# A change to a kernel

A Trainium2 kernel in Tile. Each change is traced through the code before it is run; then its result is given, and at the end why.

## The reference

~~~python
import jax, jax.numpy as jnp
from jax import lax
import numpy as np
D_MODEL = 1024
BATCH = 1
SEQ = 2048
DEPTH = 1
GRID_W = 64
HEAD_DIM = 64
A_HEADS = D_MODEL // (2 * HEAD_DIM)
A_KV_HEADS = A_HEADS // 4
A_WINDOW = 128
A_BLOCK = 128
B_HEADS = D_MODEL // (2 * HEAD_DIM)
B_KH_MAX = 8
B_KW = 16
D_FF = 4 * D_MODEL
EPS = 1e-6
A_WIDTH = A_HEADS * HEAD_DIM
A_KV_WIDTH = A_KV_HEADS * HEAD_DIM
B_WIDTH = B_HEADS * HEAD_DIM
IN_WIDTH = A_WIDTH + 2 * A_KV_WIDTH + 3 * B_WIDTH + 2 * D_MODEL
kernel_name = "hybrid_window_gqa_natten_gated_encoder"
def rms_norm(x, g):
    xf = x.astype(jnp.float32)
    var = jnp.mean(xf * xf, axis=-1, keepdims=True)
    return (xf * lax.rsqrt(var + EPS)).astype(x.dtype) * g
def alibi_slopes(n):
    return 2.0 ** (-8.0 * jnp.arange(1, n + 1, dtype=jnp.float32) / n)
def windowed_gqa(q, k, v, sink):
    b, s, _, d = q.shape
    nb = s // A_BLOCK
    grp = A_HEADS // A_KV_HEADS
    qb = q.reshape(b, nb, A_BLOCK, A_KV_HEADS, grp, d)
    pad = ((0, 0), (A_BLOCK, A_BLOCK), (0, 0), (0, 0))
    kp = jnp.pad(k, pad)
    vp = jnp.pad(v, pad)
    slopes = alibi_slopes(A_HEADS).reshape(A_KV_HEADS, grp)
    sink_f = sink.astype(jnp.float32).reshape(A_KV_HEADS, grp)
    scale = d ** -0.5
    def block(i):
        qi = qb[:, i]
        ki = lax.dynamic_slice_in_dim(kp, i * A_BLOCK, 3 * A_BLOCK, axis=1)
        vi = lax.dynamic_slice_in_dim(vp, i * A_BLOCK, 3 * A_BLOCK, axis=1)
        q_pos = i * A_BLOCK + jnp.arange(A_BLOCK)
        k_pos = (i - 1) * A_BLOCK + jnp.arange(3 * A_BLOCK)
        dist = jnp.abs(q_pos[:, None] - k_pos[None, :])
        valid = (dist <= A_WINDOW) & (k_pos[None, :] >= 0) & (k_pos[None, :] < s)
        sc = jnp.einsum('bqkgd,bskd->bkgqs', qi, ki).astype(jnp.float32) * scale
        sc = sc - slopes[:, :, None, None] * dist.astype(jnp.float32)
        sc = jnp.where(valid, sc, -jnp.inf)
        sink_col = jnp.broadcast_to(sink_f[None, :, :, None, None], sc.shape[:-1] + (1,))
        p = jax.nn.softmax(jnp.concatenate([sc, sink_col], axis=-1), axis=-1)[..., :-1]
        return jnp.einsum('bkgqs,bskd->bqkgd', p.astype(v.dtype), vi)
    out = lax.map(block, jnp.arange(nb))
    return jnp.moveaxis(out, 0, 1).reshape(b, s, A_WIDTH)
def neighborhood_attn(q, k, v, rpb):
    b, s, h, d = q.shape
    rows = s // GRID_W
    kh = min(B_KH_MAX, rows)
    qg = q.reshape(b, rows, GRID_W, h, d)
    kg = k.reshape(b, rows, GRID_W, h, d)
    vg = v.reshape(b, rows, GRID_W, h, d)
    cols = jnp.arange(GRID_W)
    col_start = jnp.clip(cols - B_KW // 2, 0, GRID_W - B_KW)
    col_idx = col_start[:, None] + jnp.arange(B_KW)[None, :]
    dc = col_idx - cols[:, None] + (B_KW - 1)
    rpb_f = rpb.astype(jnp.float32)
    scale = d ** -0.5
    def row(r):
        r0 = jnp.clip(r - kh // 2, 0, rows - kh)
        kr = lax.dynamic_slice_in_dim(kg, r0, kh, axis=1)
        vr = lax.dynamic_slice_in_dim(vg, r0, kh, axis=1)
        kn = kr[:, :, col_idx]
        vn = vr[:, :, col_idx]
        qr = lax.dynamic_index_in_dim(qg, r, axis=1, keepdims=False)
        sc = jnp.einsum('bchd,brckhd->bhcrk', qr, kn).astype(jnp.float32) * scale
        dr = r0 + jnp.arange(kh) - r + (B_KH_MAX - 1)
        bias = rpb_f[:, dr[:, None, None], dc[None, :, :]]
        sc = sc + jnp.transpose(bias, (0, 2, 1, 3))[None]
        p = jax.nn.softmax(sc.reshape(b, h, GRID_W, kh * B_KW), axis=-1)
        p = p.reshape(b, h, GRID_W, kh, B_KW).astype(v.dtype)
        return jnp.einsum('bhcrk,brckhd->bchd', p, vn)
    out = lax.map(row, jnp.arange(rows))
    return jnp.moveaxis(out, 0, 1).reshape(b, s, B_WIDTH)
def setup_inputs(seed: int = 0) -> dict:
    key = jax.random.key(seed)
    ks = jax.random.split(key, 14)
    f32 = jnp.float32
    def nrm(k, shape, scale):
        return jax.random.normal(k, shape, f32) * scale
    return {
        "x": nrm(ks[0], (BATCH, SEQ, D_MODEL), 1.0),
        "norm_mix": 1.0 + nrm(ks[1], (DEPTH, D_MODEL), 0.02),
        "w_in": nrm(ks[2], (DEPTH, D_MODEL, IN_WIDTH), D_MODEL ** -0.5),
        "b_gate": nrm(ks[3], (DEPTH, 2 * D_MODEL), 0.01),
        "sink": nrm(ks[4], (DEPTH, A_HEADS), 0.5),
        "rpb": nrm(ks[5], (DEPTH, B_HEADS, 2 * B_KH_MAX - 1, 2 * B_KW - 1), 0.1),
        "w_proj_a": nrm(ks[6], (DEPTH, A_WIDTH, D_MODEL), A_WIDTH ** -0.5),
        "w_proj_b": nrm(ks[7], (DEPTH, B_WIDTH, D_MODEL), B_WIDTH ** -0.5),
        "w_out": nrm(ks[8], (DEPTH, D_MODEL, D_MODEL), D_MODEL ** -0.5),
        "norm_mlp": 1.0 + nrm(ks[9], (DEPTH, D_MODEL), 0.02),
        "w_up": nrm(ks[10], (DEPTH, D_MODEL, D_FF), D_MODEL ** -0.5),
        "w_down": nrm(ks[11], (DEPTH, D_FF, D_MODEL), D_FF ** -0.5),
        "norm_final": 1.0 + nrm(ks[12], (D_MODEL,), 0.02),
    }
def reference(x, norm_mix, w_in, b_gate, sink, rpb, w_proj_a, w_proj_b, w_out,
              norm_mlp, w_up, w_down, norm_final):
    b, s, _ = x.shape
    sizes = [A_WIDTH, A_KV_WIDTH, A_KV_WIDTH, B_WIDTH, B_WIDTH, B_WIDTH, D_MODEL, D_MODEL]
    offsets = [int(o) for o in np.cumsum(sizes)[:-1]]
    for l in range(DEPTH):
        h = rms_norm(x, norm_mix[l])
        z = h @ w_in[l]
        q_a, k_a, v_a, q_b, k_b, v_b, g_a, g_b = jnp.split(z, offsets, axis=-1)
        y_a = windowed_gqa(q_a.reshape(b, s, A_HEADS, HEAD_DIM),
                           k_a.reshape(b, s, A_KV_HEADS, HEAD_DIM),
                           v_a.reshape(b, s, A_KV_HEADS, HEAD_DIM), sink[l])
        y_b = neighborhood_attn(q_b.reshape(b, s, B_HEADS, HEAD_DIM),
                                k_b.reshape(b, s, B_HEADS, HEAD_DIM),
                                v_b.reshape(b, s, B_HEADS, HEAD_DIM), rpb[l])
        gates = jax.nn.sigmoid((jnp.concatenate([g_a, g_b], axis=-1) + b_gate[l])
                               .astype(jnp.float32)).astype(x.dtype)
        merged = (gates[..., :D_MODEL] * (y_a @ w_proj_a[l])
                  + gates[..., D_MODEL:] * (y_b @ w_proj_b[l]))
        x = x + merged @ w_out[l]
        h2 = rms_norm(x, norm_mlp[l])
        x = x + jnp.square(jax.nn.relu(h2 @ w_up[l])) @ w_down[l]
    return rms_norm(x, norm_final)
_drawn_inputs = setup_inputs
def setup_inputs(seed=0):
    import zlib
    import numpy as np
    out = dict(_drawn_inputs(seed))
    spreads = {}
    factors = {'norm_mix': 8.0,
     'b_gate': 39.19,
     'sink': 8.0,
     'rpb': 6.998,
     'norm_mlp': 9.203,
     'norm_final': 8.252}
    for name, (base, spread) in spreads.items():
        noise = np.random.default_rng([zlib.crc32(name.encode()), seed]).standard_normal(out[name].shape)
        drawn = base * np.exp(spread * noise) if base else spread * noise
        out[name] = __import__('jax').numpy.asarray(drawn.astype(out[name].dtype))
    for name, factor in factors.items():
        out[name] = (out[name] * factor).astype(out[name].dtype)
    return out
~~~

## The kernel

This version passes the check below. Parts that the changes do not touch are left out, as marked.

~~~python
from contextlib import ExitStack, nullcontext
import concourse.bass as bass
import concourse.tile as tile
from concourse import mybir
from concourse.masks import make_identity
from concourse._compat import with_exitstack
F32 = mybir.dt.float32
F32R = mybir.dt.float32r
AF = mybir.ActivationFunctionType
ALU = mybir.AluOpType
PSUM = bass.MemoryType.PSUM
DRAM = bass.MemoryType.DRAM
D = 1024
S = 2048
HD = 64
AH = 8
BH = 8
FF = 4096
EPS = 1e-6
P = 128
KC = D // P
NB = 4
BT = 512
# ... lines 24 to 26 left out
O_QA, O_KA, O_VA, O_QB, O_KB, O_VB, O_GA, O_GB = 0, 512, 640, 768, 1280, 1792, 2304, 3328
# ... lines 28 to 74 left out
def encoder_layer(ctx, tc, x, norm_mix, w_in, b_gate, sink, rpb, w_pa, w_pb, w_out,
                  norm_mlp, w_up, w_down, norm_final, dist_a, mask_b, out):
    nc = tc.nc
    V, A, G, PE, SY = nc.vector, nc.scalar, nc.gpsimd, nc.tensor, nc.sync
    def pool(name, side=None, space=None, stack=None):
        kw = {"reuse_waits": "tile"} if space is not DRAM else {}
# ... lines 81 to 87 left out
    cp = pool("cp", side="left")
    cr = pool("cr", side="right")
# ... lines 90 to 96 left out
    def T(pl, shape, dt, tag, bufs):
        n_t[0] += 1
        pl = pl[tag] if isinstance(pl, dict) else pl
        return pl.tile(shape, dt, tag=tag, bufs=bufs, name=f"{tag}_{n_t[0]}")
# ... lines 101 to 103 left out
    bg = cp.tile([P, 24], F32, name="bg")
    sink_t = cp.tile([P, AH], F32, name="sink_t")
    power = cr.tile([P, 1], F32, name="power")
    G.memset(power, -0.5)
    warm = cp.tile([P, 1], F32, name="warm")
    G.memset(warm, 1.0)
# ... lines 110 to 116 left out
    ks_a = [dp.tile([2, P, S // 2], F32, name=f"ks_a{m}") for m in range(2)]
    vs_a = [dp.tile([2, P, 8, P], F32, name=f"vs_a{m}") for m in range(2)]
    qs_b = [dp.tile([2, P, 4, 4, P], F32, name=f"qs_b{t}") for t in range(4)]
    ks_b = [dp.tile([2, P, S], F32, name=f"ks_b{t}") for t in range(4)]
# ... lines 121 to 125 left out
    y_a = [dp.tile([256, S], F32, name=f"y_a{g}") for g in range(2)]
    y_b = [dp.tile([P, S], F32, name=f"y_b{t}") for t in range(4)]
    x2d = [dp.tile([BT, D], F32, name=f"x2d{b}") for b in range(NB)]
    tabs = [dp.tile([BH, T_ROWS * w], F32, name=f"tab{n}") for n, w in enumerate((24, 32, 24))]
# ... lines 130 to 135 left out
    def split_weights(raw, hl, eng):
        A.copy(hl[:, 0], raw)
        eng.tensor_tensor(out=hl[:, 1], in0=raw, in1=hl[:, 0].bitcast(F32), op=ALU.subtract)
    def slice_of(parts):
        return split_slice(load_slice(parts), V)
    def load_slice(parts):
        raw = T(wp, [P, KC, P], F32, "raw", 3)
        at = 0
        for ap, n in parts:
# ... lines 145 to 147 left out
    def split_slice(raw, eng=G):
        hl = T(wp, [P, 2, KC, P], F32R, "whl", 2)
        split_weights(raw, hl, eng)
        return hl
    def cols(w, c, n=P):
        return w[:, c : c + n]
    def mm3(ps, lh, ll, rh, rl, first, last):
        PE.matmul(ps, lh, rh, start=first, stop=False)
        PE.matmul(ps, lh, rl, start=False, stop=False)
        PE.matmul(ps, ll, rh, start=False, stop=last)
    def feature_tile(ps, hl, pages):
        hi, lo = pages
        for k in range(KC):
            mm3(ps, hl[:, 0, k, :], hl[:, 1, k, :], hi[k // 4][:, k % 4, :], lo[k // 4][:, k % 4, :],
                k == 0, k == KC - 1)
    last_dma = [None]
    def load_tile(pl, tag, bufs, rows):
# ... lines 165 to 171 stand in the diff
            half = t[:, n * 512 : (n + 1) * 512]
            if n and other is not None:
                V.tensor_tensor_reduce(out=other(), in0=half, in1=half, scale=1.0 / D if mean else 1.0, scalar=0.0,
                                       op0=ALU.mult, op1=ALU.add, accum_out=st[:, 1:2])
                continue
            A.activation(junk, half, AF.Square, scale=float(D) ** -0.5 if mean else 1.0, accum_out=st[:, n : n + 1])
# ... lines 178 to 185 stand in the diff
                A.activation(t, t, AF.Copy, scale=rstd_of(pl, t, jp, True, small, other))
# ... lines 187 to 195 stand in the diff
            last_dma[0] = SY.dma_start(dv[a][:, 8 * g : 8 * g + 8], h3[32 * a : 32 * a + 32]).ins
    def by_token(c):
        return c.rearrange("p (t a c) -> p t a c", t=4, a=4)
    def by_place(c):
        return c.rearrange("p (a t c) -> p t a c", t=4, a=4)
    def turned(ps, tiles, k):
        for t in range(4):
            PE.transpose(ps[:, t * P : (t + 1) * P], tiles[t][:, k * P : (k + 1) * P], ident)
    def add(eng, out, a, b, op=ALU.add):
        return eng.tensor_tensor(out=out, in0=a, in1=b, op=op).ins
    rounded = [None]
    def split(src, hi, lo, eng):
        rounded[0] = A.copy(hi, src).ins
        return eng.tensor_tensor(out=lo, in0=src, in1=hi.bitcast(F32), op=ALU.subtract).ins
    def mm3s(ps, lh, ll, rh, rl, first, last):
        PE.matmul(ps, lh, rh, start=first, stop=False, skip_group_check=True)
        PE.matmul(ps, lh, rl, start=False, stop=False, skip_group_check=True)
        PE.matmul(ps, ll, rh, start=False, stop=last, skip_group_check=True)
    def halves(t):
        return t[:, 0:2], t[:, 2:4]
    def ring(stack, tag, shape, dt, bufs, side="right"):
        pl = pool(f"r_{tag}", side=side, stack=stack)
        return lambda: T(pl, shape, dt, tag, bufs)
    PAGE = [P, 4, BT]
    xf = x[0]
    s_z = ExitStack()
    s_zp = ExitStack()
# ... lines 223 to 227 left out
    def zbank(pl, bufs=1):
        n_ps[0] += 1
        return pl.tile([P, 512], F32, tag="b", bufs=bufs, name=f"zb_{n_ps[0]}")
    s_h = ExitStack()
    in_page = {n: ring(s_h, f"zh{n}", PAGE, F32R, 2, "left") for n in (1, 2, 6, 3)}
    in_raw = ring(s_z, "zraw", PAGE, F32, 4, "left")
    s_x = ExitStack()
    xp = pools(s_x, "left", ("xin",), "x0")
    in_sum = ring(s_z, "zS", [P, 4, 256], F32, 2)
    in_v2 = ring(s_z, "zv2", [P, 1024], F32, 1)
    in_page[5] = ring(s_z, "zh5", PAGE, F32R, 2)
    in_c = ring(s_z, "zc", [P, BT], F32, 9)
    in_e = ring(s_z, "ze", [P, 2, BT], F32, 3)
    in_whl = ring(s_z, "zwhl", [P, 2, 4, 256], F32R, 3)
    s_kv = ExitStack()
    kvw = ring(s_kv, "kvw", [P, 4, 256], F32, 2)
    xp.update(pools(s_kv, "right", ("junk", "st"), "x0"))
# ... lines 245 to 249 left out
    def x_tiles(pl, b, bufs):
        out = []
        for t in range(4):
            xt = T(pl, [P, D], F32, "xin", bufs) if t < bufs else in_v2()
# ... lines 254 to 262 left out
    ORDER = (1, 2, 5, 6, 7, 4, 3)
    def in_weights(c, w):
        return [row_half(c, w, p) for p in range(2)]
    def left_parts(src, w, eng):
        hl = in_whl()[:, :, :, 0:w]
        last_part[0] = split(src, hl[:, 0], hl[:, 1], eng)
        return hl
    last_part = [None]
    def in_left(ws, w, skip=(), order=ORDER):
        a11, a21 = ws[0][:, :, 0:w], ws[0][:, :, w : 2 * w]
        a12, a22 = ws[1][:, :, 0:w], ws[1][:, :, w : 2 * w]
        def parts(src, eng):
            return left_parts(src, w, eng)
        s1, s2 = None, None
        for n in order:
            if n in skip:
                continue
            if n == 5:
                s1 = in_sum()[:, :, 0:w]
                add(V, s1, a21, a22)
            elif n == 6:
                add(V, a21, a11, a21, ALU.subtract)
                s2 = in_sum()[:, :, 0:w]
                add(V, s2, a22, a21, ALU.subtract)
            elif n == 3:
                add(V, a12, a12, s2, ALU.subtract)
            yield parts({1: a11, 2: a12, 5: s1, 6: s2, 7: a21, 4: a22, 3: a12}[n], V)
    def v_parts(col, b, vt, p2, v2):
# ... lines 291 to 303 left out
        hi, lo = (vv[(slice(None),) * z + (n,)] for n in range(2))
        A.copy(hi.bitcast(F32R), p2v)
        V.tensor_tensor(out=lo.bitcast(F32R), in0=p2v, in1=hi, op=ALU.subtract)
        return out
    def qk_parts(col, b, src, t2):
        th, tl = t2[:, 0], t2[:, 1]
        if O_QB <= col < O_VB:
            if col < O_KB:
                pv = src.rearrange("p (r j c) -> p j r c", r=8, j=4)
                hv, hr, lr = (flipped(t) for t in (th, th.bitcast(F32R), tl.bitcast(F32R)))
            else:
                pv = src.rearrange("p (q r x) -> p q r x", q=2, r=4)
                hv, hr, lr = (t.rearrange("p (q x r) -> p q r x", q=2, r=4)
                              for t in (th, th.bitcast(F32R), tl.bitcast(F32R)))
            A.copy(hr, pv)
            V.tensor_tensor(out=lr, in0=pv, in1=hv, op=ALU.subtract)
        else:
            scale = 1.0 if col == O_KA else 0.125
            A.activation(th.bitcast(F32R), src, AF.Copy, scale=scale)
            V.scalar_tensor_tensor(out=tl.bitcast(F32R), in0=src, scalar=scale, in1=th,
                                   op0=ALU.mult, op1=ALU.subtract)
        parts = [(e, t2[e * 64 : e * 64 + 64]) for e in range(2)]
        if col < O_KA:
            dst, h = qs_a[col // 256][b // 2], col // P % 2 * 2
            dst = dst.rearrange("(z p) h i q -> p z h (i q)", z=2)
            return [(dst[:, :, h + e, b % 2 * BT : (b % 2 + 1) * BT], t) for e, t in parts]
        if O_QB <= col < O_KB:
            dst = qs_b[(col - O_QB) // P]
            return [(dst[e].rearrange("(z p) b j q -> p z b (j q)", z=2)[:, :, b], t) for e, t in parts]
        dst, o = (ks_a[b // 2], b % 2 * BT) if col == O_KA else (ks_b[(col - O_KB) // P], b * BT)
        return [(dst[e].rearrange("(z p) t -> p z t", z=2)[:, :, o : o + BT], t) for e, t in parts]
# ... lines 335 to 354 left out
    def half_tanh(out, z, f):
        A.activation(out, z, AF.Tanh, scale=0.5, bias=bg[:, f : f + 1])
    def in_quad(c, w, lf, right, ybanks=ypool, zbanks=zpool):
# ... lines 358 to 360 left out
        for n in ORDER:
            hl, (rh, rl) = next(lf), right[n]
# ... lines 363 to 396 left out
    def in_seeded(c, w, lf, right, b0=0):
        x, y, z = [None] * 2, [None] * 2, [None] * 2
        u2, c22 = [None] * 2, [None] * 2
        for n in ORDER_3:
            hl, (rh, rl) = next(lf), right[n]
# ... lines 402 to 431 left out
    def scaled(out, ps, k):
        A.activation(out, ps, AF.Copy, scale=g_mix[:, k : k + 1])
    def scaled_less(out, ps, k, t):
        return V.scalar_tensor_tensor(out=out, in0=ps, scalar=g_mix[:, k : k + 1], in1=t, op0=ALU.mult,
                                      op1=ALU.subtract).ins
    gate_quads = [(O_GA + n * BT, 256) for n in range(4)]
    QUADS = [(O_KA, P), (O_QA, 256), (O_QB, 256), *gate_quads[:2], (O_KB, 256), (O_VB, 256), *gate_quads[2:]]
# ... lines 439 to 444 left out
    tiles = [x_tiles(xp, 0, 8), None]
    with nc.allow_non_contiguous_dma(reason="small per-feature vectors"):
# ... lines 447 to 451 left out
    tiles[1] = x_tiles(xp, 1, 8)
    ws1.append(row_half(*QUADS[1], 1))
    with tc.issue_after(last_dma[0]), nc.allow_non_contiguous_dma(reason="small per-feature vectors"):
        SY.dma_start(bg[:, 0:16], b_gate[0].rearrange("(k p) -> p k", p=P))
        SY.dma_start(sink_t, bcast(sink[0], AH))
    G.tensor_scalar(bg[:, 0:16], bg[:, 0:16], 0.5, 1.0, ALU.mult, ALU.mult)
    normalised(xp, tiles[0], other=in_c)
    right = {n: (in_page[n](), in_page[n]()) for n in (1, 2)}
# ... lines 460 to 471 left out
    normalised(xp, tiles[1], by_scalar=True, other=in_c)
# ... lines 473 to 490 left out
        right[n] = (in_page[n](), in_page[n]())
# ... lines 492 to 512 left out
        right[n] = (in_page[n](), in_page[n]())
# ... lines 514 to 543 left out
    def wo_parts(k, own):
        rows = [own(), own()]
# ... lines 546 to 550 left out
        def part(n, src):
            hi = in_c()
# ... lines 553 to 568 left out
    def own():
        return T(xp, [P, D], F32, "xin", 3)
    def h1_sums(k):
        lo, hi = own(), own()
# ... lines 573 to 613 left out
    for q in range(2, len(QUADS)):
# ... lines 615 to 629 left out
        if q == SECOND:
            right, b0 = right2, 2
# ... lines 632 to 636 left out
        lf = list(in_left(ws, QUADS[q][1], (1, 2) if q == 2 else (), ORDER if q == 2 else ORDER_3))
# ... lines 638 to 678 left out
    def load_ka(g, m, lo=0, hi=S // 2):
# ... lines 680 to 685 left out
    def attn_a(u, g, i):
        c0, c1 = (1 if i == 0 else 0), (2 if i == 15 else 3)
        lo, hi = c0 * P, c1 * P
# ... lines 689 to 709 left out
        A.activation(nm, mx, AF.Copy, scale=-1.0)
        V.tensor_tensor(out=es, in0=sink_t[:, 4 * g : 4 * g + 4], in1=mx, op=ALU.subtract)
# ... lines 712 to 714 left out
        V.tensor_tensor(out=sm, in0=sm, in1=es, op=ALU.add)
# ... lines 716 to 734 left out
        for c in range(c0, c1):
            pt = psum("pt", 2)
            for h in range(4):
                last = PE.transpose(pt[:, h * P : (h + 1) * P], s[:, h, c * P : (c + 1) * P], ident).ins
            marks.append(last)
            ph = T(ap_, [P, 512], F32R, "ph", 3)
            pl = T(ap_, [P, 512], F32R, "pl", 3)
# ... lines 742 to 757 left out
    def drive(units, live, last, ahead=2):
# ... lines 759 to 778 left out
    def in_chunks(ps, hl, pages):
        hi, lo = pages
# ... lines 781 to 802 left out
    def y_pages(b0):
        at, n = now[0], 0
        for b in (b0, b0 + 1):
            ypages[b] = [in_page[(6, 3, 1, 2)[b]]() for _ in range(2)]
            for g in range(2):
                h, l = (halves(t)[g] for t in ypages[b])
                SY.dma_start(l.bitcast(F32), y_a[g][:, b * BT : (b + 1) * BT].rearrange("(c p) t -> p c t", p=P))
                with tc.issue_after(casts[min(at + 3 + n + n // 2, len(casts) - 1)]):
                    A.copy(h, l.bitcast(F32))
                    V.tensor_tensor(out=l, in0=l.bitcast(F32), in1=h.bitcast(F32), op=ALU.subtract)
                n += 1
    casts, now, v_loads, q_loads = [], [0], [], []
    def load_z(f, b, i, tied=True):
        z = T(wp, [P, 2, BT], F32, "z", 4)
        u = now[0] // 4 + 2
        with tc.issue_after(v_loads[u]) if tied and u < len(v_loads) else nullcontext():
# ... lines 819 to 821 left out
    def proj_tiles(f):
# ... lines 823 to 827 left out
        for b in (0, 2):
            for i in range(2):
# ... lines 830 to 832 left out
                for j in range(2):
                    hi, lo = ypages[b + j]
                    ps = psum("mm", 1) if f + b < 8 else psum("s", 3)
                    for c in range(4):
                        cc = 4 * i + c
                        mm3(ps, hl[:, 0, cc, :], hl[:, 1, cc, :], hi[:, c], lo[:, c], c == 0, c == 3)
# ... lines 839 to 853 left out
    for n, g, m in ((4, 0, 0), (9, 0, 1), (14, 1, 1)):
        drive((attn_a(u, *units_a[u]) for u in range(at, n)), live, False)
        with tc.issue_after(began[n - 1]):
# ... lines 857 to 861 left out
    paced(fill, given, 84, 92, 12, last=True)
    del marks[:]
    flush(queue=SY)
    s_a.close()
    s_b = ExitStack()
    bp = pools(s_b, "right", ("masks", "kb0", "qb", "braw0", "stb", "biass0", "biass1", "biasl", "braw1", "kb1"), "b")
    bp.update(pools(s_b, "left", ("sb0", "sb1", "vb0", "vb1", "sb2", "vb2", "phb", "plb"), "b"))
    boff, bstart, btotal = bias_layout()
    n_raw, n_short = [0], [0]
    masks = T(bp, [P, btotal], mybir.dt.bfloat16, "masks", 1)
    with tc.issue_after(began[20]):
        SY.dma_start(masks, mask_b)
    jstart = {0: bstart[0], 1: bstart[2], 2: bstart[4]}
    def load_raw(h, jt):
        j = (0, 1, 3)[jt]
        w = B_W[j]
        raw = T(bp, [P, 512], F32, f"braw{(n_raw[0] + 1) % 2 if n_raw[0] > 1 else 0}", 1)[:, : 16 * w]
# ... lines 879 to 881 left out
        if n_raw[0] < 3:
            with tc.issue_after(began[20]):
                SY.dma_start(raw, src)
        else:
            G.dma_start(raw, src)
        return raw
    def make_bias_b(raw, jt):
# ... lines 889 to 891 left out
        t = T(bp, [P, 40 * w], F32, "biasl" if jt == 1 else f"biass{1 - n_short[0] % 2}", 1)
        for i in (0, 1, 3):
# ... lines 894 to 896 left out
            out, mask, rows = t[:, o : o + n], masks[:, jstart[jt] + o : jstart[jt] + o + n], raw[:, at : at + n]
            G.tensor_tensor(out=out.rearrange("p (q x r) -> p q x r", x=w, r=4),
                            in0=rows.rearrange("p (q r x) -> p q x r", x=w, r=4),
                            in1=mask.rearrange("p (q x r) -> p q x r", x=w, r=4), op=ALU.add)
        return t
    def load_k(h):
        k = T(bp, [P, 2, S], F32R, f"kb{h % 2}", 1)
        kd = ks_b[h // 2][h % 2]
        for to, src in ((k[:, 0], kd), (k[0:64, 1], kd[64:128]), (k[64:128, 1], kd[0:64])):
            behind_load = v_loads if h == 1 else q_loads
            with tc.issue_after(behind_load[-1]) if h else nullcontext():
                SY.dma_start(to.bitcast(F32), src)
            yield k
    def attn_b(n_u, h, j, k, bias):
# ... lines 911 to 913 left out
        q = T(bp, [P, 4, P], F32R, "qb", 3)
        q_loads.append(SY.dma_start(q.bitcast(F32), qs_b[t][e][:, :, j]).ins)
        yield
        v = T(bp, [P, 8, P], F32R, f"vb{n_u % 3}", 1)
        v_loads.append(SY.dma_start(v[: 4 * w].rearrange("p (b c) d -> p b (c d)", b=4).bitcast(F32),
                                    vs_b[t][4 * B_C0[j] : 4 * (B_C0[j] + w), :, e * 256 : e * 256 + 256]).ins)
        st = T(bp, [P, 4, 4], F32, "stb", 8)
# ... lines 921 to 923 left out
        for i in range(4):
# ... lines 925 to 931 left out
            si = T(bp, [P, 512], F32, f"sb{n_u % 3}", 4)
            V.tensor_tensor_reduce(out=si[:, :n], in0=ps[:, :n], in1=bias[:, o : o + n], scale=1.0, scalar=-3.0e38,
                                   op0=ALU.add, op1=ALU.max, accum_out=mx[:, i : i + 1])
            s.append(si)
        A.activation(nm, mx, AF.Copy, scale=-0.125)
        for i in range(4):
            n = B_NR[i] * w
            A.activation(s[i][:, :n], s[i][:, :n], AF.Exp, bias=nm[:, i : i + 1], scale=0.125,
                         accum_out=sm[:, i : i + 1])
        V.reciprocal(ri, sm)
        for i in range(4):
            n = B_NR[i] * w
            G.tensor_scalar(s[i][:, :n], s[i][:, :n], ri[:, i : i + 1], 0.5, ALU.mult, ALU.mult)
        yield
        po, first = [None], [True]
        def result(pair, kp, pieces, ph, pl):
# ... lines 948 to 950 left out
            for c, i0, ni, o in pieces:
                for z, src in enumerate((ph, pl)):
# ... lines 953 to 964 left out
        for pair in range(4):
            pt = psum("pt", 2)
            at, pieces = 0, []
            for c in (2 * pair, 2 * pair + 1):
                i0, ni = B_USE[c]
                for i in range(i0, i0 + ni):
                    rr = (4 * c - B_R0[i]) * w
                    last = PE.transpose(pt[:kp, at + (i - i0) * P : at + (i - i0 + 1) * P], s[i][:, rr : rr + kp], ident)
                pieces.append((c, i0, ni, at))
                at += ni * P
            marks.append(last.ins)
            ph = T(bp, [P, 512], F32R, "phb", 3)
            pl = T(bp, [P, 512], F32R, "plb", 3)
            casts.append(A.copy(ph[:kp, :at], pt[:kp, :at]).ins)
            V.tensor_tensor(out=pl[:kp, :at], in0=pt[:kp, :at], in1=ph[:kp, :at].bitcast(F32), op=ALU.subtract)
            if pair == 0:
                pieces.reverse()
            behind(lambda pair=pair, pieces=pieces, ph=ph, pl=pl: result(pair, kp, pieces, ph, pl))
    def all_b():
        order = [(h, j) for h in range(BH) for j in ((0, 3, 1, 2) if h == 0 else range(4))]
        tables = [(h, JT[j]) for h, j in order if j != 2]
# ... lines 986 to 988 left out
        for h in range(BH):
            k = k_next
            for n, j in enumerate((0, 3, 1, 2) if h == 0 else range(4)):
# ... lines 992 to 1002 left out
    def ahead_of(units, n):
# ... lines 1004 to 1008 left out
        yield from ready
    units = ahead_of(all_b(), 1)
    drive((next(units) for _ in range(15)), live, False)
# ... lines 1012 to 1016 left out
    s_b.close()
    s_y.close()
    s_pg = ExitStack()
    p4 = pools(s_pg, "right", ("yraw",), "m")
    ring_r = ring(s_pg, "pgr", [P, 2, 2, BT], F32R, 4)
    p4.update(pools(s_pg, "right", ("z",), "m"))
    ring_l, y_behind = [None], [None]
    def load_y(m):
        ys = {}
        for j in range(2):
            ys[j] = [ring_r() for _ in range(2)]
            for c in range(4):
                raw = T(p4, [P, BT], F32, "yraw", 4)
                with tc.issue_after(y_behind[0]) if y_behind[0] else nullcontext():
# ... lines 1031 to 1035 left out
                V.tensor_tensor(out=lc, in0=raw, in1=hc.bitcast(F32), op=ALU.subtract)
# ... lines 1037 to 1042 left out
    s_h.close()
    s_pp.close()
# ... lines 1045 to 1049 left out
    h2d = [dp.tile([D, BT], F32, name=f"h2d{b}") for b in range(NB)]
    s_wo = ExitStack()
    p4x = pools(s_wo, "left", ("junk", "ht", "xr"), "m")
    s_m = ExitStack()
    ring_l[0] = ring(s_m, "pgl", [P, 2, 2, BT], F32R, 6, "left")
    p4x.update(pools(s_m, "left", ("m0", "m1", "m2", "m3"), "m"))
    p4x["st"] = cp
    with nc.allow_non_contiguous_dma(reason="small per-feature vectors"):
        SY.dma_start(g_mix, norm_mlp[0].rearrange("(k p) -> p k", p=P))
    n_bank = [0]
    def bank():
        n_bank[0] += 1
        return bank_at((n_bank[0] - 1) % 8)
    ats = [None] + [[dp.tile([P, 2, BT], F32, name=f"at{n}_{k}") for k in range(16)] for n in range(1, 8)]
    s_up = ExitStack()
    up_page, up_rings = {}, {}
    def up_homes(*tags):
# ... lines 1067 to 1073 stand in the diff
                up_page[int(t[2])] = made[t]
        up_rings.update(made)
    n_whl = [0]
    def up_whl():
        n_whl[0] += 1
        return (up_rings["whla"] if n_whl[0] % 3 == 1 else up_rings["whlb"])()
    def up_weights(q, behind=None):
        ws = []
        for p in range(2):
            w = up_rings["raw"]()
            with tc.issue_after(behind) if behind else nullcontext():
                SY.dma_start(w, w_up[0][p * BT : (p + 1) * BT, q * BT : (q + 1) * BT].rearrange("(k p) f -> p k f", p=P))
# ... lines 1086 to 1092 left out
    def up_left_steps(ws, out, behind=None, eng=V):
        a11, a21 = ws[0][:, :, 0:256], ws[0][:, :, 256:512]
        a12, a22 = ws[1][:, :, 0:256], ws[1][:, :, 256:512]
        def parts(src, eng):
            hl = up_whl()
            split(src, hl[:, 0], hl[:, 1], eng)
            return hl
        with tc.issue_after(behind) if behind else nullcontext():
            out[1] = parts(a11, V)
        yield
        s1 = up_rings["S"]()
        with tc.issue_after(behind) if behind else nullcontext():
            add(V, s1, a21, a22)
        out[5] = parts(s1, V)
        yield
        add(eng, a21, a11, a21, ALU.subtract)
        s2 = up_rings["S"]()
# ... lines 1110 to 1124 stand in the diff
    def by_gain(t, k):
        A.activation(t, t, AF.Copy, scale=g_mix[:, k : k + 1])
# ... lines 1127 to 1133 stand in the diff
            if n == 1:
                by_gain(lo, k)
            A.copy(hi.bitcast(F32R), lo)
            V.tensor_tensor(out=lo.bitcast(F32R), in0=lo, in1=hi, op=ALU.subtract)
            for z, t in enumerate((hi, lo)):
# ... lines 1139 to 1146 stand in the diff
        t1, t3, t2, t4 = b[0, 0], b[0, 1], b[1, 1], b[1, 0]
        for n, out, x, y in ((5, t1, t3, t1), (7, t3, t2, t3), (6, t2, t2, t1), (4, t4, t4, t2)):
# ... lines 1149 to 1154 stand in the diff
        def block(b, j, p):
            with tc.issue_after(wo_dma[0]) if not m else nullcontext():
                SY.dma_start(b, h2d[2 * m + j][p * BT : (p + 1) * BT, :].rearrange("(k p) t -> p k t", p=P))
            if m:
                for k in range(4):
                    by_gain(b[:, k], 4 * p + k)
            return b
        def parts(n, src, p=None):
            hi, lo = up_page[n](), up_page[n]()
            if p is None:
                for s, h, l in zip(halves(src), halves(hi), halves(lo)):
                    last = split(s, h, l, V)
            else:
                for k in range(4):
                    scaled(hi[:, k], src[:, k], 4 * p + k)
                    last = scaled_less(lo[:, k], src[:, k], 4 * p + k, hi[:, k].bitcast(F32))
            right[n] = (hi, lo)
            page_done[0] = last
# ... lines 1173 to 1178 left out
        def made(n):
            b = up_rings["raw"]()
            SY.dma_start(b, h2s_d[n].rearrange("(k p) t -> p k t", p=P))
            return b
        def loaded(n):
            right[n] = up_page[n](), up_page[n]()
            for t, d in zip(right[n], h2p_d[n]):
                SY.dma_start(t.bitcast(F32), d.rearrange("(k p) t -> p k t", p=P))
        if m:
# ... lines 1188 to 1190 left out
            parts(6, made(6))
            yield right
            parts(2, block(up_rings["raw"](), 0, 1))
            parts(7, made(7))
            parts(4, made(4))
            parts(3, block(up_rings["rb"](), 1, 1))
            return
        b11 = block(up_rings["raw"](), 0, 0)
        yield
        b12 = block(up_rings["raw"](), 1, 0)
        t = up_rings["raw"]()
        for o, x, y in zip(*map(halves, (t, b12, b11))):
            add(V, o, x, y, ALU.subtract)
        parts(1, b11, 0)
        parts(5, t, 0)
        yield
        with tc.issue_after(last_left[0]):
            gained(t, 0)
        yield
        with tc.issue_after(last_left[0]):
            gained(b12, 0)
        yield
        b22 = block(up_rings["raw"](), 1, 1)
        gained_less(t, b22, 1, t)
        parts(6, t)
        yield right
        b21 = block(up_rings["rb"](), 0, 1)
        parts(2, b21, 1)
        yield right
        gained_less(b12, b22, 1, b12)
        parts(7, b12)
        gained_less(b21, b21, 1, t)
        parts(4, b21)
        yield
        with tc.issue_after(last_square[0]):
            parts(3, b22, 1)
    def squared(c, src=None):
        if src is None:
            A.activation(c, c, AF.Relu)
        else:
            A.activation(by_token(c), by_place(src), AF.Relu)
        last_square[0] = A.activation(c, c, AF.Square).ins
    last_square = [None]
    def last_page(rights):
        for _ in range(2):
            yield
        next(rights, None)
    def up_quad(m, q, lf, right, spread):
        x, y, z = [None] * 2, [None] * 2, [None] * 2
        c1, u2, c11, c22 = [None] * 2, [None] * 2, [None] * 2, [None] * 2
        def plus(out, ps, c):
            return add(V, by_token(out), by_place(ps), by_token(c))
        def keep(n, a, c):
            stored[0] = SY.dma_start(ats[n][2 * q + a][:, m], c).ins
        for n in (1, 5, 6, 2, 7, 4, 3):
            hl, (rh, rl) = lf[n], right[n]
            last = None
            for a in range(2):
                if n == 1:
                    x[a] = bank()
                elif n == 5:
                    z[a] = bank()
                elif n == 6:
# ... lines 1254 to 1258 left out
                if n == 1:
                    c1[a] = up_rings["c"]()
                    A.copy(by_token(c1[a]), by_place(ps))
                elif n == 6:
                    u2[a] = up_rings["c"]()
                    last = plus(u2[a], ps, c1[a])
                elif n == 2:
                    c11[a] = up_rings["c"]()
                    squared(c11[a], ps)
                    keep(1, a, c11[a])
                elif n == 7:
                    c22[a] = up_rings["c"]()
                    plus(c22[a], ps, c1[a])
                    last = plus(c22[a], z[a], c22[a])
                    squared(c22[a])
                    keep(4, a, c22[a])
                elif n == 4:
                    last = plus(c1[a], ps, c1[a])
                    squared(c1[a])
                    keep(2, a, c1[a])
                elif n == 3:
                    a11, a12, a21, a22 = c11[a], c1[a], u2[a], c22[a]
                    last = plus(a21, ps, a21)
                    squared(a21)
                    s1, s2, s4 = up_rings["c"](), up_rings["c"](), up_rings["c"]()
                    add(V, s1, a21, a22)
                    keep(5, a, s1)
                    add(V, a21, a11, a21, ALU.subtract)
                    keep(7, a, a21)
                    add(V, s2, s1, a11, ALU.subtract)
                    keep(6, a, s2)
                    add(V, s4, a12, s2, ALU.subtract)
                    keep(3, a, s4)
            if last:
                with tc.issue_after(last):
                    next(spread, None)
    started = []
    def up_start():
        up_homes("raw", "whla", "whlb", "bh1", "bh5", "S")
        rights, lf = up_right(0), {}
        next(rights)
        yield
        next(rights)
        ws = up_weights(0, wo_dma[0])
        yield
        rest = up_left_steps(ws, lf, eng=G)
        started.extend((rights, lf, rest))
        for _ in range(2):
            next(rest)
        yield
    ORDER_O = (1, 2, 5, 6, 3, 7, 4)
    wo_dma, z_behind, last_left = [None], [None], [None]
    def out_operands(ms):
# ... lines 1312 to 1315 left out
        def half(n, h, w):
            a11, a21 = (ms[h][:, :, j] for j in range(2))
            a12, a22 = (ms[2 + h][:, :, j] for j in range(2))
            t = ring_l[0]()
            src = {1: a11, 2: a12, 5: a21, 6: a21, 7: a11, 4: a22, 3: a12}[n]
            if n == 5:
                add(V, src, a21, a22)
            elif n in (6, 7, 3):
                add(V, src, *{6: (a21, a11), 7: (a22, a21), 3: (a12, a21)}[n], ALU.subtract)
# ... lines 1325 to 1331 left out
    def out_products(m, operands, rows, beside):
# ... lines 1333 to 1335 left out
        for n in ORDER_O:
# ... lines 1337 to 1340 left out
            for h in range(2):
                l, r = ready[h]
                for t in range(4):
# ... lines 1344 to 1351 left out
                        continue
                    i, j = {1: (0, 0), 2: (0, 0), 5: (1, 1), 6: (0, 1), 7: (1, 1), 4: (1, 0), 3: (0, 1)}[n]
                    xc = None if n == 1 else rows[i][t][:, j * BT : (j + 1) * BT]
                    if n == 1:
                        y[t] = bank_at(t)
                        A.copy(y[t], ps)
                    else:
                        add(V, xc, ps, xc)
                    if n in (4, 3):
                        i = int(n == 4)
                        put(x2d[2 * m + i][t * P : (t + 1) * P], rows[i][t])
# ... lines 1363 to 1369 stand in the diff
            if n < 2:
                with tc.issue_after(wo_dma[0]):
                    rows[1].extend(x_row(m, 1, 2 * n + t) for t in range(2))
            elif m == 0 and n in (3, 5):
                y_behind[0] = wo_dma[0]
                if n == 3:
                    z_behind[0] = wo_dma[0]
                state["y"] = next(loads)
            elif m == 1 and n:
                if n < 5:
# ... lines 1380 to 1395 stand in the diff
        ys = state["y"]
        ms = [T(p4x, [P, 2, 2, BT], F32, f"m{i}", 1) for i in range(4)]
        hls = {}
        operands = out_operands(ms)
        n_g = [0]
        old, rows = rows, [[], []]
        def gated(f):
            if f % 2 == 0:
                hls[f // 2] = slice_of([(cols(w_pb[0], (f + i) * P), 4) for i in range(2)])
            with tc.issue_after(z_behind[0]) if m and f < 4 else nullcontext():
                gated_at(f)
        def gated_at(f):
            hl, c0 = hls[f // 2], 4 * (f % 2)
            g, ga = T(wp, [P, 2, BT], F32, "z", 4), T(p4, [P, 2, BT], F32, "z", 2)
# ... lines 1410 to 1420 left out
            add(G, ms[f // 2][:, f % 2], ga, g)
        for f in range(8):
            if m:
                i = f // 4
                turned_out(h2d[i], T(p4x, [P, 2 * BT], F32, "ht", 1), old[i], f % 4)
            gated(f)
            if f == 3:
                with tc.issue_after(last_dma[0]):
                    ready = [next(operands), next(operands)]
            if f >= 4:
                with tc.issue_after(last_dma[0]):
                    rows[0].append(x_row(m, 0, f % 4))
        if m == 1:
            s_pg.close()
            s_w.close()
        def all_operands():
            yield from ready
            yield from operands
        beside = beside_out(m)
        out_products(m, all_operands(), rows, beside)
# ... lines 1441 to 1459 stand in the diff
            lf = up_left(up_weights(0))
        next(rights, None)
        ws = None
        for q in range(8):
            lf = up_left(ws, page_done[0] if m == 0 and q == 1 else None) if q else lf
# ... lines 1465 to 1473 stand in the diff
            up_quad(m, q, lf, right, spread)
    s_up.close()
    s_dn = ctx.enter_context(ExitStack())
    dw = ring(s_dn, "dw", [P, BT], F32, 8)
    da = ring(s_dn, "da", [P, 2, BT], F32, 4)
    dwh = ring(s_dn, "dwh", [P, 2, BT], F32R, 4)
    dah = ring(s_dn, "dah", [P, 2, 2, BT], F32R, 4)
    dt = ring(s_dn, "dt", [P, BT], F32, 2)
    t2_ = ring(s_dn, "t2", [P, BT], F32, 16)
    x2_ = ring(s_dn, "x2", [P, BT], F32, 8)
    p5_ = ring(s_dn, "p5", [P, BT], F32, 8)
    junk_ = ring(s_dn, "junk", [P, BT], F32, 2)
    st_ = ring(s_dn, "st", [P, 4], F32, 16)
    gf = ring(s_dn, "gf", [P, D], F32, 1)()
    rows = [ring(s_dn, tag, [P, BT], F32, 8) for tag in "XYZW"]
    X, Y, Z, W = ([r() for _ in range(8)] for r in rows)
    SY.dma_start(gf, bcast(norm_final, D))
    G.tensor_scalar(gf, gf, float(D) ** 0.5, 1.0, ALU.mult, ALU.mult)
    def left(n, k, part=None):
        raw, hl = da(), dah()
        use = slice(0, 2) if part is None else slice(part, part + 1)
# ... lines 1495 to 1503 left out
    def make_t2(k):
        b11, b12, b22 = w_block(k, 0, 0), w_block(k, 0, 1), w_block(k, 1, 1)
        t2[k] = t2_()
        add(V, b12, b22, b12, ALU.subtract)
        add(V, t2[k], b12, b11)
    def right_raw(n, k):
# ... lines 1510 to 1515 left out
        add(V, t, *((t2[k], w) if n == 7 else (w, t2[k])), ALU.subtract)
# ... lines 1517 to 1523 left out
    def add_x2(c, i, j, t):
        r = row_of(i, t)
        xt = x2_()
        SY.dma_start(xt, x2d[r // BT][r % BT : r % BT + P, j * BT : (j + 1) * BT])
# ... lines 1528 to 1533 left out
        A.activation(junk, c, AF.Square, accum_out=sums[i, t][:, j : j + 1])
    def finish(c, i, t):
        st = sums[i, t]
        r = st[:, 2 : 3]
        V.scalar_tensor_tensor(out=r, in0=st[:, 0:1], scalar=D * EPS, in1=st[:, 1:2], op0=ALU.add, op1=ALU.add)
        G.tensor_tensor(out=r, in0=r, in1=power, op=ALU.pow)
        o = out[0, row_of(i, t) : row_of(i, t) + P]
        late, early = 1 - i, i
        V.scalar_tensor_tensor(out=c[late], in0=c[late], scalar=r, in1=gf[:, late * BT : (late + 1) * BT],
                               op0=ALU.mult, op1=ALU.mult)
        A.activation(c[early], c[early], AF.Copy, scale=r)
# ... lines 1545 to 1578 left out
    for n in (1, 6, 2, 7, 5, 3, 4):
        for group in ((range(8),) if n != 4 else (range(4), range(4, 8))):
            part = None if n != 4 else group[0] // 4
            end = 14 if n == 4 and part == 1 else 16
            banks = {t: bank() for t in group}
            def products(t, k):
                at = slice((t % 4) * P, (t % 4 + 1) * P)
                mm3s(banks[t], lf[:, 0, t // 4, at], lf[:, 1, t // 4, at], rt[:, 0], rt[:, 1], k == 0, k == 15)
            last = []
            for k in range(16):
                lf, rt = left(n, k, part), right_(n, k)
# ... lines 1590 to 1593 left out
                if k >= end:
                    last.append((k, lf, rt))
# ... lines 1596 to 1602 left out
            for t in group:
                for k, lf, rt in last:
                    products(t, k)
                if last:
                    evict(n, t, banks[t])
            if not last:
# ... lines 1609 to 1613 left out
def kernel(**inputs):
# ... lines 1615 to 1617 left out
    from concourse import mybir as _mybir
    from concourse.bass_utils import run_bass_kernel_spmd as _run
# ... lines 1620 to 1626 left out
    for i, (shape, dtype) in enumerate(_OUTS):
# ... lines 1628 to 1634 left out
~~~

## The check

Each version is built for the chip and then run in the instruction-level simulator with its race detector on. The run must end, and the outputs must be finite and agree with the reference within bounds. A version can fail by a data race, a semaphore race, a deadlock, NaN or inf, wrong values, a read of memory that it has not written, or a refusal by the build. The simulator fills memory that was never written with NaN and refuses most reads of bytes that still belong to an earlier tile. Tile gives a tile its slot at its first write; tiles of one tag take their slots in the order in which the code first writes them, while other ready work may be reordered; a deadlock over slots is found when the kernel is built. The race detector takes semaphore waits and drains, with what follows from them, as order. Queue order serves between TensorE's matmuls and transposes, except in the row-tile case below; on another engine it does not order a compute instruction's write after an earlier compute instruction's read, whatever the distance. It also counts as data races, when nothing orders them, two engines on one PSUM bank and 32-partition quadrant, reads included; two matmuls from different row tiles of one tiling mode into one bank and quadrant; and two Pool instructions in which different Q7 cores both read or both write the same 16 partitions, the cores being counted from each operand's start partition. A wait on an engine's compute instruction covers its earlier compute instructions. Most reads of SBUF or PSUM bytes last written under another tensor's name are refused, padding included.

## Change 1, to the kernel above

~~~diff
--- before.py
+++ after.py
@@ -165,7 +165,7 @@
         t = T(pl, [P, D], F32, tag, bufs)
         last_dma[0] = SY.dma_start(t, rows).ins
         return t
-    def rstd_of(pl, t, jp=None, mean=False, small=False, other=None):
+    def rstd_of(pl, t, jp=None, mean=False, small=False, other=None, into=None):
         st = T(pl, [P, 4], F32, "st", 4)
         junk = T(pl if jp is None else jp, [P, 512], mybir.dt.bfloat16 if small else F32, "junk", 1)
         for n in range(2):
@@ -178,8 +178,9 @@
         r = st[:, 2 : 3]
         V.scalar_tensor_tensor(out=r, in0=st[:, 0:1], scalar=EPS if mean else D * EPS, in1=st[:, 1:2],
                                op0=ALU.add, op1=ALU.add)
-        G.tensor_tensor(out=r, in0=r, in1=power, op=ALU.pow)
-        return r
+        into = r if into is None else into
+        G.tensor_tensor(out=into, in0=r, in1=power, op=ALU.pow)
+        return into
     def normalised(pl, tiles, jp=None, by_scalar=False, small=False, other=None):
         for t in tiles:
             if by_scalar:
@@ -187,9 +188,11 @@
             else:
                 V.tensor_scalar(t, t, rstd_of(pl, t, jp, other=other), float(D) ** 0.5, ALU.mult, ALU.mult)
     def turned_out(d, ht, tiles, g):
+        turned_parts(d, ht, [t[:, g * 256 : (g + 1) * 256] for t in tiles], g)
+    def turned_parts(d, ht, parts, g):
         hv = ht.rearrange("p (j t c) -> p t j c", j=8, t=4)
         for t in range(4):
-            V.transpose(out=hv[:, t], in_=tiles[t][:, g * 256 : (g + 1) * 256].rearrange("p (j c) -> p j c", j=8))
+            V.transpose(out=hv[:, t], in_=parts[t].rearrange("p (j c) -> p j c", j=8))
         h3 = ht.rearrange("p (j x) -> p j x", j=8)
         dv = d.rearrange("(j i) (a x) -> a i j x", i=32, a=4)
         for a in range(4):
@@ -1067,7 +1070,7 @@
         made = {}
         for t in tags:
             shape, dt, bufs = {"raw": (PAGE, F32, 5), "whla": ([P, 2, 4, 256], F32R, 1), "whlb": ([P, 2, 4, 256], F32R, 2),
-                               "S": ([P, 4, 256], F32, 2), "rb": (PAGE, F32, 1), "chunk": ([P, BT], F32, 4),
+                               "S": ([P, 4, 256], F32, 2), "rb": (PAGE, F32, 1), "chunk": ([P, 2, BT], F32, 2),
                                "c": ([P, BT], F32, 11)}.get(t, (PAGE, F32R, 2))
             made[t] = ring(s_up, f"u{t}", shape, dt, bufs)
             if t[:2] == "bh":
@@ -1110,15 +1113,15 @@
         add(eng, s2, a22, a21, ALU.subtract)
         out[6] = parts(s2, eng)
         yield
-        out[2] = parts(a12, eng)
-        yield
-        out[7] = parts(a21, eng)
-        yield
-        out[4] = parts(a22, eng)
+        out[2] = parts(a12, V)
+        yield
+        out[7] = parts(a21, V)
+        yield
+        out[4] = parts(a22, V)
         last_left[0] = rounded[0]
         yield
-        add(eng, a12, a12, s2, ALU.subtract)
-        out[3] = parts(a12, eng)
+        add(V, a12, a12, s2, ALU.subtract)
+        out[3] = parts(a12, V)
     h2s_d = {n: dp.tile([BT, BT], F32, name=f"h2sum{n}") for n in (5, 6, 7, 4)}
     h2p_d = {n: [dp.tile([BT, BT], F32, name=f"h2part{n}{z}") for z in range(2)] for n in (1, 5)}
     stored = [None]
@@ -1127,7 +1130,8 @@
     def parts_ahead(n):
         src = h2d[2] if n == 1 else h2s_d[n]
         for k in range(4):
-            lo, hi = up_rings["chunk"](), up_rings["chunk"]()
+            t = up_rings["chunk"]()
+            lo, hi = t[:, 0], t[:, 1]
             with tc.issue_after(stored[0]) if k == 0 and stored[0] else nullcontext():
                 SY.dma_start(lo, src[k * P : (k + 1) * P, :])
             yield
@@ -1139,8 +1143,10 @@
                 SY.dma_start(h2p_d[n][z][k * P : (k + 1) * P, :], t)
     def ahead(k):
         b = {}
+        for p in range(2):
+            t = up_rings["chunk"]()
+            b.update({(p, j): t[:, j] for j in range(2)})
         for j, p in ((0, 0), (1, 0), (1, 1), (0, 1)):
-            b[p, j] = up_rings["chunk"]()
             with tc.issue_after(stored[0]):
                 SY.dma_start(b[p, j], h2d[2 + j][p * BT + k * P : p * BT + (k + 1) * P, :])
             by_gain(b[p, j], 4 * p + k)
@@ -1149,6 +1155,27 @@
             yield
             add(V, out, x, y, ALU.subtract)
             SY.dma_start(h2s_d[n][k * P : (k + 1) * P, :], out)
+    def turns():
+        def rows_part(b, g):
+            t = up_rings["chunk"]().rearrange("p a c -> p (a c)").rearrange("p (t c) -> p t c", t=4)
+            with tc.issue_after(stored[0]):
+                SY.dma_start(t, x2d[2 + b].rearrange("(t p) c -> p t c", p=P)[:, :, g * 256 : (g + 1) * 256])
+            return t
+        own = up_rings["rb"]().rearrange("p (a k) c -> p a (k c)", a=2)
+        order = [(b, g) for g in (0, 2, 1, 3) for b in range(2)]
+        part = rows_part(*order[0])
+        yield
+        for n, (b, g) in enumerate(order):
+            for t in range(4):
+                A.activation(part[:, t], part[:, t], AF.Copy, scale=late_rstd(b, t))
+            yield
+            turned_parts(h2d[2 + b], own[:, n % 2], [part[:, t] for t in range(4)], g)
+            if n < 7:
+                part = rows_part(*order[n + 1])
+            yield
+    def late_rstd(b, t):
+        n = 16 + 4 * b + t
+        return bg[:, n : n + 1]
     page_done = [None]
     def up_right(m):
         right = {}
@@ -1363,7 +1390,12 @@
                         flush(1)
             if n in (4, 3):
                 flush()
-                normalised(p4x, rows[int(n == 4)], p4x, by_scalar=True, small=True)
+                i = int(n == 4)
+                if m == 0:
+                    normalised(p4x, rows[i], p4x, by_scalar=True, small=True)
+                else:
+                    for t in range(4):
+                        rstd_of(p4x, rows[i][t], p4x, True, True, into=late_rstd(i, t))
     def beside_out(m):
         loads = load_y(1) if m == 0 else up_start()
         for n in range(7):
@@ -1380,16 +1412,10 @@
                     next(loads)
                 else:
                     next(started[0])
-                if n == 6:
-                    free = T(p4x, [P, 2, 2, BT], F32, "m1", 1).rearrange("p a b c -> p a (b c)")
-                    turned_last(0, lambda g: free[:, g] if g < 2 else T(p4x, [P, 2 * BT], F32, "ht", 1), (0, 1, 2))
             yield
     def x_row(m, i, t):
         row0 = (2 * m + i) * BT + t * P
         return load_tile(p4x, "xr", 8, xf[row0 : row0 + P])
-    def turned_last(i, own, gs=range(4)):
-        for g in gs:
-            turned_out(h2d[2 + i], own(g), rows[i], g)
     state = {"y": next_y}
     rows = None
     for m in range(2):
@@ -1441,19 +1467,20 @@
     for _ in beside:
         pass
     s_m.close()
-    up_homes("bh6", "c", "bh2", "rb")
-    s_hu = ExitStack()
-    hu = ring(s_hu, "hu", [P, 2 * BT], F32, 4, "left")
+    s_wo.close()
+    up_homes("bh6", "c", "bh2", "rb", "bh7", "bh4", "chunk", "bh3")
     rights, lf, rest = started
     for _ in range(2):
         right = next(rights)
     for _ in rest:
         pass
-    turned_last(0, lambda t: hu(), (3,))
-    turned_last(1, lambda t: hu())
-    s_hu.close()
-    s_wo.close()
-    up_homes("bh3", "bh4", "chunk", "bh7")
+    def kept_ahead():
+        yield from turns()
+        yield from parts_ahead(1)
+        for k in range(4):
+            yield from ahead(k)
+        yield from parts_ahead(5)
+    kept = kept_ahead()
     for m in range(2):
         if m:
             right = next(rights)
@@ -1465,9 +1492,7 @@
             if m == 0 and q == 6:
                 rights = up_right(1)
                 next(rights)
-            spread = last_page(rights) if m == 0 and q == 0 else iter(())
-            if m == 0 and 1 <= q < 7:
-                spread = ahead(q - 2) if 2 <= q < 6 else parts_ahead(1 if q == 1 else 5)
+            spread = (kept if q else last_page(rights)) if m == 0 else iter(())
             next(spread, None)
             if q < 7:
                 ws = up_weights(q + 1, last_dma[0] if m == 0 and q == 0 else None)
~~~

### Trace

1. The diff, in order.
- `rstd_of` gains `into`; the pow result goes to `into` instead of `st[:, 2:3]`.
- `turned_out` becomes a wrapper over `turned_parts`, which takes ready slices.
- Tag `chunk`: `[P, BT]` × 4 becomes `[P, 2, BT]` × 2.
- `up_left_steps`: parts 2, 7, 4 and 3 move from `eng` to `V`.
- `parts_ahead` and `ahead` take halves of the wider chunk tiles.
- New generator `turns`: reads `x2d[2+b]`, scales, transposes into `own` (tag `rb`), writes `h2d[2+b]`. New `late_rstd`: columns 16 to 23 of `bg`.
- For m == 1 the rows are no longer normalised; only the rstd is kept.
- `turned_last`, the ring `hu` and the calls in `beside_out` go.
- `s_wo.close()` and `up_homes(...)` move earlier. `kept_ahead` chains turns, `parts_ahead(1)`, four `ahead`, `parts_ahead(5)`.
- The spread for m == 0 is `last_page` at q = 0 and the one shared `kept` at q = 1 to 7.

2. `late_rstd`: 16 + 4·b + t with b in 0..1 and t in 0..3 gives 16..23, inside `bg = cp.tile([P, 24], ...)`. Only `bg[:, 0:16]` is loaded and scaled in the printed lines. Do these columns alias `g_mix`? Its definition is left out, so nothing is decided on that. The pow reads `r` and `power`, both `[P, 1]` in SBUF, and writes `[P, 1]` in SBUF from Pool: legal.

3. Values. The old `normalised(..., by_scalar=True, small=True)` called `rstd_of` with mean=True; the new call passes `True, True` too. `put(x2d[2 * m + i]..., rows[i][t])` stores unnormalised rows, and `turns` applies `late_rstd(b, t)` per 128-row group t. The load `"(t p) c -> p t c"` puts row t·128 + p at `[p, t]`, which matches. The scale is therefore right.

4. Shapes in `turns`. A chunk `[P, 2, 512]` becomes `[P, 1024]`, then `[P, 4, 256]`; the source slice is `[128, 4, 256]`. `own` from `rb`, `[P, 4, 512]`, becomes `[P, 2, 1024]`, and `own[:, n % 2]` is the `[P, 1024]` that `turned_parts` splits as 8 × 4 × 32. These hold.

5. Is `rb` (one slot) safe? `up_right(0)` writes `b21` there. Its yields: `up_start` takes two, the steps n = 5 and 6 of `beside_out` take `next(started[0])` twice, and the `range(2)` loop takes yields 5 and 6, which loads `b21` after `up_homes` has made `rb`. The `next(rights, None)` before the q loop runs `parts(4, b21)`. `turns` starts at q = 1, so its `rb` tile comes later in code order and waits for the release of `b21`. Pages 7 and 4 need `bh7` and `bh4`, made by the earlier `up_homes`; page 3 comes at the third call of `last_page`, after `last_square` is set at n == 2. No cycle appears here.

6. Chunk slots. Each `rows_part` takes one tile; `ahead` takes two and both are dead at its end; `parts_ahead` takes one per k. Bytes per partition are 2 × 4 KiB against 4 × 2 KiB before, so the tag does not grow.

7. Moving parts 2, 7, 4 and 3 to V: `a12`, `s2` and the `whl` tiles are SBUF operands, which VectorE may read and write. Cross-engine order is Tile's. Closed.

8. Now the question of whether `kept` is advanced far enough. Its segments are counted from the code. `turns` yields once after the first `rows_part`, then twice per n for 8 values of n: 17 yields. `parts_ahead(n)` yields once per k: 4. `ahead(k)` yields before each of its 4 additions: 4. The total is 17 + 4 + 4·4 + 4 = 41 yields, so 42 calls of `next` are needed to run it to the end.

9. The calls that the loop makes. Per q there is one `next(spread, None)` before the weights. In `up_quad`, `if last:` stands in the n loop outside the a loop, and `last` is set for n = 6, 7, 4 and 3 only: 4 calls. That is 5 per q. The passing code agrees: 4 yields per spread plus the tail need exactly 5. Lines 1254 to 1258 are left out, but they stand in the branch that picks a bank and issues the products. For q = 1 to 7 the number is 7 × 5 = 35.

10. By hand. Calls 1 to 17 walk through `turns`: q = 1 to 3 use 15, and q = 4 the last two. Call 18 starts `parts_ahead(1)`; call 22 finishes it and stands at the first yield of `ahead(0)`. At q = 6, 25 calls are done, so `h2p_d[1]` is complete when `up_right(1)` is first advanced. Call 26 ends `ahead(0)` and enters `ahead(1)`; 30 enters `ahead(2)`; 34 enters `ahead(3)`; call 35, the last of q = 7, writes the n = 5 sum for k = 3 and stops before the n = 7 sum.

11. Is the remainder run elsewhere? For m = 1, `spread` is `iter(())`. The m = 1 branch does `right = next(rights)`, and no line consumes `kept` after the loop. The name is new, so an untouched left-out line cannot use it. What is left undone: rows 384 to 511 of `h2s_d[7]`, `h2s_d[6]` and `h2s_d[4]`, and all of `parts_ahead(5)`, the only writer of `h2p_d[5]`.

12. The readers. `up_right(1)` runs `parts(6, made(6))`, and `made` loads the whole of `h2s_d[n]`, 512 rows, of which only 384 were written. Later come `made(7)` and `made(4)`. `loaded(5)` reads `h2p_d[5]` for `right[5]`; its call is in lines 1188 to 1190, left out, but the printed `made(6)` suffices. In the earlier code all of these were written by q = 6.

13. Forecast. Shapes, engine operands and the `rb` and `chunk` slots close on printed lines. The shortfall of seven calls does not depend on the schedule: instructions that should write those DRAM rows are never traced, and the loads of m = 1 read them. This should be met as a read of memory never written; NaN in the second half's outputs would be the same fault seen later, and a builder refusal over the never-written `h2p_d[5]` is a smaller possibility.

Verdict before the run: it reads memory that it has not written, or goes out of bounds (chance of passing: 4 in 100).

### Result

The version produced NaN or inf.

~~~text
NonfiniteError: h2part50_11641 has 262144 nan elements, 100%
~~~

## Trying a fix

Steps 8 to 12 name the fault: `h2part50` is `h2p_d[5][0]`, and its 262144 NaN elements are all 512 × 512. The tail of `kept` must be traced before the m = 1 reads; draining it there also completes the three partial sums and keeps the spread.

~~~diff
--- before.py
+++ after.py
@@ -1484,4 +1484,6 @@
     for m in range(2):
         if m:
+            for _ in kept:
+                pass
             right = next(rights)
             lf = up_left(up_weights(0))
~~~

The drain traces the last three subtractions of `ahead(3)` and all of `parts_ahead(5)` before the second step of `up_right(1)`, so each row gets its writer first. It adds no tile tag and takes chunk slots in turn, so space and slots should hold. The remaining risk is a fault hidden by the NaN: columns 16 to 23 of `bg` may have another owner in left-out lines, which would show as wrong values. Chance of passing: 77 in 100.

The patched version passed the check.

The pass confirms that the missing tail was the fault, and no fault hidden behind it failed the check, so the doubt over columns 16 to 23 of `bg` did not come true; the patched version was not run on a chip. The patch cures. It gives up pacing for the last seven steps, which stand after the last `up_quad` of m = 0. Another place is `turns`: without the `yield` after its scaling loop, 34 calls suffice by the same count (not run).

## Why change 1 failed

The deciding rule comes from the code: a generator's instructions exist only if it is advanced, and a spread left unfinished leaves its later writes out of the program without an error from Python.

Before the change each q from 1 to 6 had its own generator of four yields, and the five calls of that q ran it to its end. The shared generator lost that match between yields and calls.

A chip would be harmed, since the writing instructions are absent and stale DRAM would be read (not run).

The trace in hindsight. The forecast named the right fault; the form it put first, a reported read of unwritten memory, was not the one seen, which was the NaN that step 13 named second and placed in the outputs. Steps 8 to 11 decided it, and the recount agrees with them. Step 9 rested partly on left-out lines of `up_quad`, and step 12 on a left-out call of `loaded(5)`; step 12 leaned on `made(6)`, which lacks only its last 128 rows, while the message names a tile with no writer at all. The failure settles that the build accepts such a tile in DRAM. Step 2's doubt about `g_mix` is not answered by that failure; the patched version keeps `late_rstd` in `bg` and gives values within the bounds.

To carry over. When separate per-iteration generators are merged into one that is paced by `next(spread, None)`, count its yields against the calls made, and check that before each read of its results it has been advanced past the instructions that write them. It need not be exhausted by then, but whatever is still unwritten after the last call must have no reader or be drained first.
